# A change to a kernel

A Trainium2 kernel in raw Bass. Each change is traced through the code before it is run; then its result is given, and at the end why.

## The inputs

From the reference program:

~~~python
D_MODEL = 2048
BATCH = 1
SEQ = 256
DEPTH = 1
RET_HEADS = 4
RET_HEAD_DIM = 256
RET_WIDTH = RET_HEADS * RET_HEAD_DIM
RET_CHUNK = 128
RET_ROPE_THETA = 10000.0
MOBA_HEADS = 8
MOBA_HEAD_DIM = 128
MOBA_WIDTH = MOBA_HEADS * MOBA_HEAD_DIM
MOBA_BLOCK = 256
MOBA_TOPK = 3
MOBA_Q_CHUNK = 64
ROPE_THETA = 500000.0
ROT_DIM = MOBA_HEAD_DIM // 4
D_FF = 5632
CONV_WIDTH = 3
EPS = 1e-6
IN_SIZES = (RET_WIDTH, RET_WIDTH, RET_WIDTH, RET_WIDTH,
            MOBA_WIDTH, MOBA_WIDTH, MOBA_WIDTH,
            D_MODEL, D_MODEL)
IN_TOTAL = sum(IN_SIZES)
BRANCH_WIDTH = 1024
N_BRANCH = 3
A_HEADS = 8
A_KV_HEADS = 2
A_HEAD_DIM = 128
A_WIDTH = A_HEADS * A_HEAD_DIM
IDX_HEADS = 16
IDX_DIM = 64
TOPK_MAX = 256
IDX_SCALE = (IDX_DIM ** -0.5) * (IDX_HEADS ** -0.5)
A_SCALE = A_HEAD_DIM ** -0.5
B_HEADS = 8
B_Q_RANK = 512
B_KV_RANK = 256
B_NOPE = 128
B_ROPE = 64
B_QK_DIM = B_NOPE + B_ROPE
B_V = 128
B_WIDTH = B_HEADS * B_V
B_SCALE = B_QK_DIM ** -0.5
ROPE_THETA_2 = 10000.0
def setup_inputs(seed=0):
    out = dict(first_inputs(seed))
    for name, value in second_inputs(seed + 1).items():
        if name != "x":
            out[name + "_2"] = value
    return out
def setup_inputs(seed=0):
    import zlib
    import numpy as np
    out = dict(_drawn_inputs(seed))
    spreads = {}
    factors = {'ret_norm_w': 3.061,
     'conv_b': 6.304,
     'norm_g_2': 5.932,
     'mem_norm_g_2': 8.0,
     'a_q_norm_g_2': 8.0,
     'a_k_norm_g_2': 8.0,
     'b_q_lat_norm_g_2': 8.0,
     'b_kv_lat_norm_g_2': 8.0,
     'b_q_norm_g_2': 8.0,
     'b_k_norm_g_2': 8.0,
     'c_q_norm_g_2': 8.0,
     'c_k_norm_g_2': 8.0}
    for name, (base, spread) in spreads.items():
        noise = np.random.default_rng([zlib.crc32(name.encode()), seed]).standard_normal(out[name].shape)
        drawn = base * np.exp(spread * noise) if base else spread * noise
        out[name] = __import__('jax').numpy.asarray(drawn.astype(out[name].dtype))
    for name, factor in factors.items():
        out[name] = (out[name] * factor).astype(out[name].dtype)
    return out
~~~

## The kernel

This version passes the check below. Parts that the changes do not touch are left out, as marked.

~~~python
from contextlib import ExitStack
import concourse.bass as bass
import numpy as np
from concourse import mybir
F32 = mybir.dt.float32
F32R = mybir.dt.float32r
I32 = mybir.dt.int32
ALU = mybir.AluOpType
ACT = mybir.ActivationFunctionType
AX_X = mybir.AxisListType.X
ds = bass.ds
P = 128
D = 2048
S = 256
T = S // P
FF = 5632
CH = 512
GK = 2
KT = D // P
# ... lines 20 to 24 left out
W = 1024
# ... lines 26 to 29 left out
FT = CH // P
NFT = 2 * FF // P
CAUS = 3 * P
# ... lines 33 to 49 left out
MOBA0, RET0, C0, A0, B0, HEADS = 0, 8, 12, 16, 24, 28
# ... lines 51 to 57 left out
NPAR = _columns(PAR, ("attn", KT), ("ffn", KT), ("norm2", KT), ("mem", KT), ("ret", 8), ("aq", 1), ("ak", 1),
                ("lat", 6), ("cq", 2), ("ck", 2), ("bqn", 1), ("bkn", 1), ("brope", 128), ("conv", 4 * NFT), ("rel", 32))
CON = {}
NCON = _columns(CON, ("ident", P), ("eps", 32), ("half", 32), ("mask", CAUS), ("rcos", S), ("rsin", S),
                ("mcos", 64), ("msin", 64), ("freq", 32), ("lo", 1), ("hi", 1), ("hpi", 1))
def make_constants():
    c = np.zeros((P, NCON + 4 * CAUS), np.float32)
# ... lines 65 to 71 left out
    decay = np.zeros((P, 4, CAUS))
# ... lines 73 to 101 left out
class At:
    def __init__(self, base, i=0, per=0):
        self.base, self.i, self.per = base, i, per
    def count(self, k=0):
        return self.base + k + self.i * self.per if self.per else self.base + k
    def slot(self, k):
        return (self.base + k) % RING
    def turn(self, k):
        n = (self.base + k) // RING
        return n + self.i * (self.per // RING) if self.per else n
class Chain:
    def __init__(self, wait, sem):
        self.wait, self.sem, self.total, self.k, self.i, self.per = wait, sem, 0, 0, 0, 0
# ... lines 115 to 126 left out
def build(nc, x_in, mem_in, w_stream, params, final_w, pos_pack, constants, out):
    with ExitStack() as ctx:
# ... lines 129 to 138 left out
        KB = 1024
# ... lines 140 to 143 left out
        PA = sb("PA", [P, T, 4096], F32, at_pa)
        PAC = sb("PAC", [P, 8, T, CH], F32, at_pa)
        PB = sb("PB", [P, T, D], F32, at_pb)
        ROWS = sb("ROWS", [P, T, D], F32, at_pa)
        MEMR = sb("MEMR", [P, T, D], F32, at_pa + 16 * KB)
        HROWS = sb("HROWS", [P, KT // 2, S], F32, at_pa + 24 * KB)
        MEMT = sb("MEMT", [P, KT, 2, S], F32R, at_pb)
        MEMX = sb("MEMX", [P, KT, S], F32, at_pa)
# ... lines 152 to 156 left out
        KVB = sb("KVB", [P, T, 2048], F32, at_u0)
        U = [sb("U0", [P, 8, 2, S], F32R, at_u0), sb("U1", [P, 8, 2, S], F32R, at_u1),
# ... lines 159 to 161 left out
        FU = sb("FU", [P, FT, S + 2], F32, at_u1)
# ... lines 163 to 165 left out
        DECAY = sb("DECAY", [P, 4, CAUS], F32, at_u2 + 8 * KB)
        CKV = sb("CKV", [P, T, 2 * W], F32, at_sgx)
        JUNK = sb("JUNK", [P, T, D], F32, at_u1)
        MT = sb("MT", [P, KT, S], F32, at_u1)
        BIAS = sb("BIAS", [P, REL_HEADS, CAUS], F32, at_u2)
        BIASL = sb("BIASL", [P, REL_HEADS, CAUS], F32, at_u1)
# ... lines 172 to 177 left out
        QK = sb("QK", [P, 2, T, 256], F32, at_x)
        QKT = sb("QKT", [P, 2, 2, S], F32, at_x + 4 * KB)
        QKR = QKT[:].rearrange("p z c s -> p (z c s)").rearrange("p (z t c s) -> p z t c s", z=2, t=T, c=2)
        SC = sb("SC", [P, 512], F32, at_x + 8 * KB)
        PR = sb("PR", [P, 512], F32, at_x + 10 * KB)
        PT = sb("PT", [P, 512], F32, at_x + 12 * KB)
        OF = sb("OF", [P, T, 256], F32, at_x + 14 * KB)
        VH = sb("VH", [P, 2, T, P], F32, at_u2 + 14 * KB)
        OFT = sb("OFT", [P, 2, S], F32, at_u2 + 14 * KB)
# ... lines 187 to 193 left out
        BSC = sb("BSC", [P, 2, CAUS], F32, at_x + 12 * KB)
        BTMP = sb("BTMP", [P, 256], F32, at_x + 15 * KB)
        BPR = sb("BPR", [P, 2, CAUS], F32, at_sgx + 8 * KB)
        BPT = sb("BPT", [P, 2, CAUS], F32, at_sgx + 11 * KB)
# ... lines 198 to 220 left out
        PS = ctx.enter_context(nc.psum_tensor("PS", [P, 8, 512], F32))
# ... lines 222 to 229 left out
        def rows_turned(br, h):
            return br is RET or br is CMEM and not isinstance(h, int)
# ... lines 232 to 283 left out
        probs = sem("probs")
        probs_scaled = sem("probs_scaled")
        v_copied = sem("v_copied")
        pt_done = sem("pt_done")
        pt_ready = sem("pt_ready")
# ... lines 289 to 311 left out
        x_stored = sem("x_stored")
        x_back = sem("x_back")
        idx_fixed = sem("idx_fixed")
        idx_tr = sem("idx_tr")
        idx_ready = sem("idx_ready")
        idx_dots = sem("idx_dots")
        idx_relu = sem("idx_relu")
        idx_sum = sem("idx_sum")
        sel_ready = sem("sel_ready")
        a_ms = sem("a_ms")
        bq_sq = sem("bq_sq")
        bk_sq = sem("bk_sq")
        bq_ms = sem("bq_ms")
        bk_ms = sem("bk_ms")
        lat_ms = sem("lat_ms")
        lat_rstd = sem("lat_rstd")
        lat_rows = sem("lat_rows")
        half_done = sem("half_done")
        out_ready = sem("out_ready")
        out_stored = sem("out_stored")
        dve_chain = sem("dve_chain")
        pool_chain = sem("pool_chain")
        act_chain = sem("act_chain")
        pool_held = sem("pool_held")
        block = ctx.enter_context(nc.Block())
        MOBA = dict(d=[128], causal=True, dv=128, scale=128 ** -0.5, u=1)
# ... lines 338 to 343 stand in the diff
        def pairs_ahead(q):
            return [k for k in range(2 * q + 2 if q else 0, 2 * q + 4) if k < KT]
        PAIRS = 8
        TOPK_AT = 2 * PAIRS + 2
        HALF = KT // 2
        def h3_tiles(p):
            return range(2 * p - 18, 2 * p - 16) if 9 <= p < 13 else ()
        TURNED = NCH - 1
        DVE_MEM0 = 3
        POOL_SPLITS = NCH * GW + 1
        last_tiles = [12, 13, 14, 15]
        @block.sync
        def _(sp):
            stream = w_stream.rearrange("g p (k n) -> g p k n", k=GK)
            def load(g, g_index, slot):
                sp.dma_start(RAW[:, slot], stream[g_index].rearrange("g p k n -> (g p) k n")).then_inc(raw_landed[slot], 16)
            half = CH // 2
            sp.dma_start(X[:, :, 0:half], rows(x_in)[:, :, 0:half]).then_inc(x_begun, 16)
            sp.dma_start(X[:, :, half:CH], rows(x_in)[:, :, half:CH]).then_inc(x_first[0], 16)
            for g in range(1, RING):
                load(g, ds(g, 1), g)
                for c in ((), (1,), (), (2, 3))[g]:
                    cols = slice(c * CH, (c + 1) * CH)
                    sp.dma_start(X[:, :, cols], rows(x_in)[:, :, cols]).then_inc(x_first[c], 16)
            with sp.Fori(1, GROUPS // RING) as r:
                for s in range(RING):
# ... lines 370 to 375 left out
        def _(pool):
            def hold(sem, value):
                pool.wait_ge(sem, value)
                pool.sem_inc(pool_held, 1)
            ch = Chain(hold, pool_chain)
            link = ch.link
            def rstd(n, ready, done_sem, value, ms=MS):
# ... lines 383 to 385 left out
                if done_sem is None:
# ... lines 387 to 481 left out
            link(pool.tensor_copy(QK[:, 1, :, 0:64], PAC[:, 7, :, IK]))
            pool.tensor_copy(QK[:, 1, :, 64:P], PAC[:, 7, :, IK]).then_inc(idx_fixed, 1)
            with pool.Fori(0, 2) as i:
                for p in range(4):
                    hold(idx_tr, At(1 + p, i, 4).count())
                    src = PAC[:, ds(i + 5, 1), :, p * P:(p + 1) * P].rearrange("p a t d -> p (a t) d")
                    pool.tensor_copy(QK[:, 0, :, 0:P], src).then_inc(idx_fixed, 1)
# ... lines 489 to 499 left out
            with pool.Fori(0, 2) as kv:
                for r in range(4):
                    hold(qk_tr, At(A0 + r, kv, 4).count(1))
                    q = PAC[:, ds(kv, 1), :, r * P:(r + 1) * P].rearrange("p a t d -> p (a t) d")
                    if r == 0:
                        pool.tensor_tensor(QK[:, 1, :, 0:P], PAC[:, 2, :, ds(kv * P, P)],
# ... lines 506 to 537 left out
        def _(pe):
# ... lines 539 to 575 left out
            def transposes(name, src, ks):
                for k in ks:
# ... lines 578 to 580 left out
                    for t in range(T):
                        ins = pe.transpose(PS[:, 4 + at % 4, t * P:(t + 1) * P], src[:, t, k * P:(k + 1) * P], ident)
                    ins.then_inc(tr_done, 1)
            def as_it_arrives(name, src):
                def before(q):
# ... lines 586 to 588 left out
                    transposes(name, src, pairs_ahead(q))
# ... lines 590 to 592 left out
                pe.wait_ge(qk_fixed, H.count(1))
                pe.wait_ge(head_out, H.count(1))
                for a in range(parts):
                    for c, n in enumerate(br["d"]):
                        for t in range(T):
                            ins = pe.transpose(PS[0:n, 4 + a, c * S + t * P:c * S + (t + 1) * P],
                                               QK[:, a, t, c * P:c * P + n], ident)
                ins.then_inc(qk_tr, 1)
            def head_scores(br, H):
                pe.wait_ge(qkt_ready, H.count(1))
                last = len(br["d"]) - 1
                if br is RET:
                    for s, cols in enumerate((slice(0, S), slice(S, CAUS))):
                        for c in range(2):
                            ins = pe.matmul(PS[:, 6, cols], QKR[:, 1, s, c, :], QKR[:, 0, s:T, c, :],
                                            start=c == 0, stop=c == last)
                    ins.then_inc(scores, 1)
                    pe.sem_inc(pt_done, 1)
                    return
                col = 0
                for t in range(T):
                    keys = (t + 1) * P if br["causal"] else S
                    for c, n in enumerate(br["d"]):
                        q, k = QKT[0:n, 0, c, t * P:(t + 1) * P], QKT[0:n, 1, c, 0:keys]
                        if br is CMEM:
                            q, k = QKR[:, 0, t, c, :], QKR[:, 1, :, c, :]
# ... lines 619 to 624 stand in the diff
                    ins = pe.transpose(PS[:, 7, b * P:(b + 1) * P], PR[:, b * P:(b + 1) * P], ident)
                ins.then_inc(pt_done, 1)
            def moba_probs(H, M):
                pe.wait_ge(probs_scaled, M.count(1))
                head_probs(MOBA, H)
            def moba_output(H, M, r):
                pe.wait_ge(v_copied, M.count(1))
                pe.wait_ge(head_out, H.count(1))
                pe.wait_ge(pt_ready, H.count(1))
                pe.matmul(PS[:, 4, 0:S], VH[:, r, 0], PT[:, 0:S], start=True, stop=False)
                ins = pe.matmul(PS[:, 4, P:S], VH[:, r, 1], PT[:, S:CAUS], start=False, stop=True)
                ins.then_inc(ot_done, 1)
                pe.sem_inc(pv_done, 1)
            def head_values(br, H, v):
                pe.wait_ge(pt_ready, H.count(1))
                dv = br["dv"]
                blocks = ([[0], [1, 2]] if br["causal"] else [[0, 1], [2, 3]])
                for t in range(T):
                    for s, b in enumerate(blocks[t]):
                        ins = pe.matmul(PS[:, 4, t * dv:(t + 1) * dv], PT[:, b * P:(b + 1) * P], v(s),
                                        start=s == 0, stop=s == len(blocks[t]) - 1)
                ins.then_inc(pv_done, 1)
            def head_output(br, H):
                pe.wait_ge(o_rows, H.count(1))
                for c in range(br["dv"] // P):
                    for t in range(T):
                        ins = pe.transpose(PS[:, 5, c * S + t * P:c * S + (t + 1) * P], OF[:, t, c * P:(c + 1) * P], ident)
                ins.then_inc(ot_done, 1)
            def head_steps(br, H, v, at=(0, 1, 3, 4, 6), parts=2):
                return dict(zip(at, (lambda: head_transpose(br, H, parts), lambda: head_scores(br, H), lambda: head_probs(br, H),
                                     lambda: head_values(br, H, v), lambda: head_output(br, H))))
            pe.sem_inc(qk_tr, 1)
            pe.sem_inc(idx_tr, 1)
            pe.sem_inc(bias_done, 2)
# ... lines 659 to 691 left out
            def moba_step(i, p):
                for r in range(2):
                    H = At(MOBA0 + r, i, 2)
                    if p - 8 * r == 3:
                        pe.wait_ge(qk_tr, H.count(2))
                        pe.sem_inc(qkt_ready, 1)
                        head_scores(MOBA, H)
                    elif p - 8 * r == 6:
                        moba_probs(H, At(r, i, 2))
                    elif p - 8 * r == 7:
                        moba_output(H, At(r, i, 2), r)
            product_loop("ret_proj", 4, [(GD, HT)] * 2, moba_step)
            def ret_step(i, p):
                H = At(RET0, i, 1)
                st = head_steps(RET, H, lambda s: PA[:, s, ds(i * 256 + 2 * W, 256)], (None, 6, None, 7, None))
                if p == 6:
                    pe.wait_ge(head_out, H.count(1))
                    pe.wait_ge(qk_tr, H.count(2))
                    pe.sem_inc(qkt_ready, 1)
                if p in st:
                    st[p]()
# ... lines 713 to 736 left out
            pe.sem_inc(tr_done, FT * TURNED)
# ... lines 738 to 778 left out
            def h2_rest(q):
                pe.wait_ge(tr_lo, TR["h2"] + 2 * q + 2)
                if q == GD - 1:
                    pe.sem_inc(tr_done, HALF)
# ... lines 783 to 785 left out
            with pe.Fori(0, FB - 1) as b:
# ... lines 787 to 792 left out
                def chunk_free(c):
                    if c == 0:
                        pe.wait_ge(down_added, At(4, b, 4).count())
                    elif c == 2:
                        pe.wait_ge(up_turned, At(3, b, 2).count())
                    elif c == 3:
# ... lines 799 to 803 left out
            def last_free(c):
                if c == 0:
                    pe.wait_ge(down_added, 4 * FB)
                elif c == 1:
                    pe.wait_ge(up_turned, 2 * FB)
                elif c == 3:
# ... lines 810 to 817 left out
            def h3_rest(p):
                if p < GD:
                    pe.wait_ge(tr_lo, TR["h3"] + 2 * p + 2)
                if p == GD - 1:
                    pe.sem_inc(tr_done, HALF)
            products("c_proj", [(GD, HT)] * 2, 0, None, h3_rest)
            product_loop("c_proj", 2, [(GD, HT)] * 2, first=1)
            def c_step(i, p):
                H = At(C0, i, 1)
                st = head_steps(CMEM, H, lambda s: CKV[:, s, ds(i * 256 + W, 256)], (None, 9, 11, 12, 14))
                if p == 9:
                    pe.wait_ge(head_out, H.count(1))
                if p in st and not (p == 14 and rows_turned(CMEM, i)):
                    st[p]()
            product_loop("a_proj", 3, [(GD, HT)] * 2, c_step)
            for m, cols in ((0, CH), (1, LASTA)):
                product(At(GROUP0["a_proj"] + 6 * GD), At(PROD0["a_proj"] + 6 + m), m * GD, GD, HT,
                        lambda p: c_step(3, p), None, cols)
            def index_step(_, p):
                if p % 2 and p // 2 < PAIRS:
                    pe.wait_ge(idx_fixed, p // 2 + 2)
                    if p == 1:
                        for t in range(T):
                            pe.transpose(PS[:, 5, t * P:(t + 1) * P], QK[:, 1, t, 0:P], ident)
                    for t in range(T):
                        ins = pe.transpose(PS[:, 4, t * P:(t + 1) * P], QK[:, 0, t, 0:P], ident)
                    ins.then_inc(idx_tr, 1)
                elif p % 2 == 0 and 0 < p // 2 <= PAIRS:
                    k = p // 2 - 1
                    pe.wait_ge(idx_ready, k + 1)
                    pe.wait_ge(idx_relu, k + 1)
                    for j in range(2):
                        q = slice(64 * j, 64 * j + 64)
                        pe.matmul(PS[:, 6 + j, 0:P], QKT[q, 0, 0, 0:P], QKT[q, 1, 0, 0:P], start=True, stop=True)
                        ins = pe.matmul(PS[:, 6 + j, P:CAUS], QKT[q, 0, 0, P:S], QKT[q, 1, 0, :], start=True, stop=True)
                    ins.then_inc(idx_dots, 1)
            products("b_proj", [(GD, HT)] * 3, 0, index_step)
            def latent_tiles(_, p):
                if 3 <= p < 6:
                    pe.wait_ge(lat_rows, 1)
# ... lines 858 to 864 stand in the diff
            products("gates_b0", [(GD, HT)], 0, latent_tiles)
            pe.wait_ge(tr_lo, TR["lat"] + 6)
            product_loop("merge_c", 2, [(GD, HT), (GW, U[0])] * 2, a_step)
            g0, n0 = GROUP0["b_up"], PROD0["b_up"]
            for c in range(3):
                product(At(g0), At(n0 + c), 2 * c, 2, LATT)
            for c in range(4):
                product(At(g0), At(n0 + 3 + c), 6 + c, 1, LATT[:, 4:6])
            def pair_transpose(H):
                pe.wait_ge(qk_fixed, H.count(1))
                pe.wait_ge(head_out, H.count(1))
                for a in range(2):
                    for r in range(2):
                        for t in range(T):
                            pe.transpose(PS[:, 4 + a, r * S + t * P:r * S + (t + 1) * P], BN[:, a, r, t, :], ident)
                for a in range(2):
                    for t in range(T):
                        ins = pe.transpose(PS[:, 6, a * S + t * P:a * S + (t + 1) * P],
                                           BQK[:, 8 + a * T + t], ident)
                ins.then_inc(qk_tr, 1)
            def pair_scores(H):
                pe.wait_ge(qkt_ready, H.count(1))
                pe.wait_ge(head_out, H.count(1))
                cols = (slice(0, P), slice(P, CAUS))
                for r in range(2):
                    for t in range(T):
# ... lines 891 to 898 left out
            def pair_probs(H):
                pe.wait_ge(probs, H.count(1))
# ... lines 901 to 903 left out
                ins.then_inc(pt_done, 1)
            def pair_values(H, i):
                pe.wait_ge(pt_ready, H.count(1))
# ... lines 907 to 919 left out
            def b_step(i, p):
# ... lines 921 to 923 left out
                elif p == 4:
                    pair_scores(H)
                elif p == 7:
                    pair_probs(H)
                elif p == 8:
                    pair_values(H, i)
                elif p == 10:
# ... lines 931 to 937 left out
            pe.sem_inc(tr_done, FT * TURNED)
# ... lines 939 to 958 left out
        def _(act):
# ... lines 960 to 966 left out
            def evacuate(n, end, dst):
                act.wait_ge(group_used, end)
                pair = 2 * (n.base % 2)
                act.activation(dst, PS[:, pair:pair + 2, :], ACT.Copy).then_inc(prod_free, 1)
            def evacuations(name, g, i, p, per_iter, dst, func=ACT.Copy, inv=None):
                if p % GD == GD - 1:
# ... lines 973 to 976 left out
                    o = dst(i * (per_iter * CH) + c * CH if n.per else c * CH)
                    if inv is not None:
# ... lines 979 to 985 left out
            def project(name, iters, dst, steps=None, links=0, first=0, func=ACT.Copy):
                with act.Fori(first, iters) as i:
                    ch.enter(i, links)
                    g = At(GROUP0[name], i, 2 * GD)
                    for p in range(2 * GD):
                        split(g, p + RING)
                        evacuations(name, g, i, p, 2, dst, func, XR[:, 0:T] if name in ("moba_proj", "ret_proj", "gates_ret") else None)
# ... lines 993 to 995 left out
            def mean_squares(pairs, scale, done, junk=None):
                for n, (src, acc) in enumerate(pairs):
                    o = junk if junk is not None else PS[:, 4:8, :].rearrange("p b n -> p (b n)")
                    ins = act.activation(o, src, ACT.Square, scale=scale, accum_out=acc)
# ... lines 1000 to 1006 left out
            def transposed(name, dst, ks, gain):
                for k in ks:
                    at = TR[name] + k
                    act.wait_ge(tr_done, at + 1)
                    act.activation(dst[:, k, 0, :], PS[:, 4 + at % 4, 0:S], ACT.Copy,
                                   scale=par(gain, k) if gain else 1.0).then_inc(tr_hi, 1)
            def head_transpose(br, H, gains, parts=2):
                act.wait_ge(qk_tr, H.count(2))
                for a in range(parts):
                    whole = len(set(br["d"])) == 1 and not gains
                    for c, n in enumerate([P] if whole else br["d"]):
                        w = S * len(br["d"]) if whole else S
                        dst = QKT[:, a].rearrange("p c s -> p (c s)")[0:n, c * S:c * S + w]
                        ins = act.activation(dst, PS[0:n, 4 + a, c * S:c * S + w], ACT.Copy,
# ... lines 1021 to 1029 left out
            def head_exp(br, H, M):
                act.wait_ge(maxima, M.count(1))
                cut = P if br["causal"] else S
                end = CAUS if br["causal"] else 2 * S
                act.activation(PR[:, 0:cut], SC[:, 0:cut], ACT.Exp, bias=NM[:, 0:1], accum_out=RS[:, 0:1])
                act.activation(PR[:, cut:end], SC[:, cut:end], ACT.Exp, bias=NM[:, 1:2], accum_out=RS[:, 1:2]).then_inc(probs, 1)
            def head_probs(br, H):
                act.wait_ge(pt_done, H.count(1))
                n = CAUS if br["causal"] else 512
                act.activation(PT[:, 0:n], PS[:, 7, 0:n], ACT.Copy).then_inc(pt_ready, 1)
            def head_output(br, H, h):
                act.wait_ge(ot_done, H.count(1))
                nd = br["dv"] // P
                bank = 4 if br is MOBA else 5
                for c in range(nd):
                    dst = U[br["u"]][:, ds(h * nd + c, 1), 0, :]
                    src = OFT[:, c:c + 1] if rows_turned(br, h) else PS[:, bank:bank + 1, c * S:(c + 1) * S]
                    ins = act.activation(dst, src, ACT.Copy,
                                         scale=par("ret", h * nd + c) if br is RET else 1.0)
# ... lines 1049 to 1054 left out
            def head_steps(br, H, M, h, gains=None, at=(0, 1, 3, 6), parts=2):
                return dict(zip(at, (lambda: head_transpose(br, H, gains, parts), lambda: head_exp(br, H, M),
                                     lambda: head_probs(br, H), lambda: head_output(br, H, h))))
            act.dma_start(PARAM[:, 0:KT], params[:, 0:KT]).then_inc(attn_loaded, 16)
            act.dma_start(RAW[:, 0], w_stream.rearrange("g p (k n) -> g p k n", k=GK)[0]).then_inc(raw_landed[0], 16)
            act.sem_inc(prod_free, 2)
            act.wait_ge(warm_ready, 1)
            act.activation(JK[:, 0:2], JK[:, 0:2], ACT.Copy)
            act.sem_inc(bias_copied, 1)
            act.sem_inc(bias_stored, 16)
            act.sem_inc(idx_relu, 1)
# ... lines 1066 to 1107 left out
            def moba_step(i, p):
                for r in range(2):
                    st = head_steps(MOBA, At(MOBA0 + r, i, 2), At(r, i, 2), i * 2 + r, None, (None, 3, 6, 7))
                    if p - 8 * r in st:
                        st[p - 8 * r]()
# ... lines 1113 to 1139 left out
            def ret_step(i, p):
                H = At(RET0, i, 1)
                if p == 7:
                    act.wait_ge(pv_done, H.count(1))
                    mean_squares([(PS[:, 4, t * 256:(t + 1) * 256], MS[:, t:t + 1]) for t in range(T)], 1 / 16.0, o_ms, PR[:, 0:256])
                elif p == 11:
# ... lines 1146 to 1211 left out
            def taps(u, feature, blk):
                act.wait_ge(up_turned, u.count(1))
                if blk is not None:
# ... lines 1215 to 1298 left out
            def c_step(i, p):
# ... lines 1300 to 1303 left out
                st = head_steps(CMEM, At(C0, i, 1), At(8, i, 1), i, None, (None, 10, 11, 15 if rows_turned(CMEM, i) else 14))
                if p in st:
                    st[p]()
            def c_block(i):
                g = At(GROUP0["a_proj"], i, 2 * GD)
                for p in range(2 * GD):
                    split(g, p + RING)
                    if p % GD == GD - 1:
                        c = p // GD
                        dst = PAC[:, ds(i * 2 + c, 1)].rearrange("p a t n -> p (a t) n")
                        evacuate(At(PROD0["a_proj"] + c, i, 2), g.count(p + 1), dst)
# ... lines 1315 to 1321 left out
            squares = [(PAC[:, h // 4, t, h % 4 * P:(h % 4 + 1) * P], MST[:, 0, t, h:h + 1]) for h in range(8) for t in range(T)]
            squares += [(PAC[:, 2, t, h * P:(h + 1) * P], MST[:, 1, t, h:h + 1]) for h in range(2) for t in range(T)]
            def index_step(p):
# ... lines 1325 to 1329 left out
                elif p % 2 == 0 and 0 < p // 2 <= PAIRS:
# ... lines 1331 to 1333 left out
                    act.activation(SC[:, 0:CAUS], PS[:, 6, 0:CAUS], ACT.Relu)
                    act.activation(PR[:, 0:CAUS], PS[:, 7, 0:CAUS], ACT.Relu).then_inc(idx_relu, 1)
                elif p == TOPK_AT:
                    act.activation(PAC[:, 3:5], PAC[:, 3:5], ACT.Silu).then_inc(gate_ready, 1)
                elif p > TOPK_AT:
                    for src, acc in squares[4 * (p - TOPK_AT - 1):4 * (p - TOPK_AT)]:
                        link(act.activation(JK[:, 0:P], src, ACT.Square, scale=P ** -0.5, accum_out=acc))
            def latent_squares(t):
                act.activation(JUNK[:, t, 0:512], PB[:, t, 0:512], ACT.Square, scale=512 ** -0.5, accum_out=MS[:, t:t + 1])
                act.activation(JUNK[:, t, 512:768], PAC[:, 7, t, KV_LAT], ACT.Square, scale=1 / 16.0, accum_out=MS[:, 2 + t:3 + t])
                return act.activation(JUNK[:, t, 768:832], PAC[:, 7, t, KPE], ACT.Square, scale=192 ** -0.5,
                                      accum_out=MS[:, 4 + t:5 + t])
            act.wait_ge(prod_free, 2 + PROD0["b_proj"])
            for p in range(3 * GD):
                g = At(GROUP0["b_proj"])
                split(g, p + RING)
                if p == 9:
                    act.wait_ge(prod_free, 2 + PROD0["b_proj"] + 1)
                    latent_squares(0)
                if p == 11:
                    latent_squares(1).then_inc(lat_ms, 1)
                evacuations("b_proj", g, 0, p, 3, lambda c: PB[:, :, c + (PB_Z - CH if c else 0):c + (PB_Z if c else CH)])
                index_step(p)
            act.sem_inc(a_ms, 1)
            def gates_b(name, chunk, count, steps=None):
                for p in range(count * GD):
                    split(At(GROUP0[name]), p + RING)
                    evacuations(name, At(GROUP0[name]), 0, p, count, lambda c: gate_chunk(chunk * CH + c), ACT.Sigmoid)
                    if steps:
                        steps(p)
            def latent_steps(p):
                if p == 2:
                    act.activation(PB[:, :, PB_Z:PB_Z + W], PB[:, :, PB_Z:PB_Z + W], ACT.Silu).then_inc(gate_ready, 1)
                elif 3 <= p < 6:
                    transposed("lat", LATT, [2 * p - 6, 2 * p - 5], "lat")
# ... lines 1369 to 1375 stand in the diff
            g0, n0 = GROUP0["b_up"], PROD0["b_up"]
            scale = 192 ** -0.5
            def square_q(c):
                act.wait_ge(prod_free, 2 + n0 + c + 1)
                cols = slice(c * CH, (c + 1) * CH)
                return act.activation(SQQ[:, :, cols], QB[:, :, cols], ACT.Square, scale=scale)
            def square_k(c):
                act.wait_ge(prod_free, 2 + n0 + 3 + c + 1)
                src = KVB[:, :, c * CH:(c + 1) * CH].rearrange("p t (h d) -> p t h d", h=2)[:, :, :, 0:P]
                return act.activation(SQK[:, :, 2 * c:2 * c + 2, :], src, ACT.Square, scale=scale)
            for p in range(10):
                split(At(g0), p + RING)
                if p == 0:
                    act.wait_ge(head_out, A0 + 8 + 1)
                    act.wait_ge(prod_free, 2 + n0)
                if p < 6 and p % 2:
                    evacuate(At(n0 + p // 2), g0 + p + 1, QB[:, :, p // 2 * CH:(p // 2 + 1) * CH])
                if p in (2, 4):
                    square_q(p // 2 - 1)
                if p >= 6:
                    evacuate(At(n0 + 3 + p - 6), g0 + p + 1, KVB[:, :, (p - 6) * CH:(p - 5) * CH])
                if p == 6:
                    square_q(2).then_inc(bq_sq, 1)
                if p > 6:
                    square_k(p - 7)
            square_k(3).then_inc(bk_sq, 1)
            gates_b("gates_b1", 1, 1)
            def b_step(i, p):
# ... lines 1404 to 1408 left out
                elif p == 2:
# ... lines 1410 to 1413 left out
                elif p == 5:
                    act.wait_ge(maxima, At(20, i, 1).count(1))
                    for t, cols in enumerate((slice(0, P), slice(P, CAUS))):
# ... lines 1417 to 1419 left out
                    ins.then_inc(probs, 1)
                elif p == 7:
                    act.wait_ge(pt_done, H.count(1))
                    act.activation(BPT[:], PS[:, 4:6, 0:CAUS], ACT.Copy).then_inc(pt_ready, 1)
                elif p == 10:
# ... lines 1425 to 1452 left out
        def _(dve):
# ... lines 1454 to 1465 left out
            def scaled_rows(dst, src, t, gain=None, cols=slice(0, D), inv=MS):
                if gain is None:
                    return dve.tensor_scalar(dst[:, t, cols], src[:, t, cols], inv[:, t:t + 1], None, ALU.mult)
                return dve.scalar_tensor_tensor(out=dst[:, t, cols], in0=src[:, t, cols], scalar=MS[:, t:t + 1],
# ... lines 1470 to 1476 left out
            def transposed(name, dst, ks, gain):
                for k in ks:
                    at = TR[name] + k
                    dve.wait_ge(tr_hi, at + 1)
                    hi, ps = dst[:, k, 0, :].bitcast(F32), PS[:, 4 + at % 4, 0:S]
                    if gain:
                        ins = dve.scalar_tensor_tensor(out=dst[:, k, 1, :], in0=ps, scalar=par(gain, k), in1=hi,
                                                       op0=ALU.mult, op1=ALU.subtract)
                    else:
                        ins = dve.tensor_tensor(dst[:, k, 1, :], ps, hi, ALU.subtract)
                    ins.then_inc(tr_lo, 1)
            def rows_turn_half(n, parts):
                dve.wait_ge(norm_rows, n)
                for m in parts:
                    a, b = m // 4, m % 4
                    src = ROWS[32 * a:32 * a + 32].rearrange("p t (k d) -> p t k d", k=KT)[:, :, HALF:KT, 32 * b:32 * b + 32]
                    dst = HROWS[32 * b:32 * b + 32].rearrange("p k (t s) -> p t k s", t=T)[:, :, :, 32 * a:32 * a + 32]
                    ins = dve.transpose(dst, src)
# ... lines 1495 to 1501 left out
            def head_scores(br, H, M, h):
                dve.wait_ge(scores, H.count(1))
                if br is RET:
                    dve.tensor_tensor(PT[:, 0:CAUS], PS[:, 6, 0:CAUS], DECAY[:, ds(h, 1), :].rearrange("p a n -> p (a n)"),
                                      ALU.mult).then_inc(pt_ready, 1)
                    dve.sem_inc(probs, 1)
                    return
                if br["causal"]:
                    mask = BIAS[:, ds(h, 1), :].rearrange("p a n -> p (a n)") if br is ASP else con("mask")
                    link(dve.scalar_tensor_tensor(out=SC[:, 0:CAUS], in0=PS[:, 6, 0:CAUS], scalar=br["scale"], in1=mask,
                                                  op0=ALU.mult, op1=ALU.add))
                    cut, end = P, CAUS
# ... lines 1514 to 1518 left out
            def head_values(br, H, gate):
                dv = br["dv"]
                if br is RET:
                    dve.wait_ge(o_rstd, At(H.base - RET0, H.i, H.per).count(1))
                    inv = MS
                else:
                    dve.wait_ge(probs, H.count(1))
                    link(dve.reciprocal(RI[:], RS[:]))
                    inv = RI
                dve.wait_ge(pv_done, H.count(1))
                if dv > P:
                    dve.wait_ge(ot_done, H.count())
                for t in range(T):
                    o, ps = OF[:, t, 0:dv], PS[:, 4, t * dv:(t + 1) * dv]
                    if gate is None:
                        ins = dve.tensor_scalar(o, ps, inv[:, t:t + 1], None, ALU.mult)
                    else:
                        ins = dve.scalar_tensor_tensor(out=o, in0=ps, scalar=inv[:, t:t + 1], in1=gate(t),
                                                       op0=ALU.mult, op1=ALU.mult)
                ins.then_inc(o_rows, 1)
            def moba_turn(H, a0):
                dve.wait_ge(qk_fixed, H.count(1))
                for a in (a0, a0 + 1):
                    for b in range(4):
                        src = QK[32 * a:32 * a + 32, :, :, 32 * b:32 * b + 32]
                        dst = QKT[32 * b:32 * b + 32, :, 0, :].rearrange("p z (t s) -> p z t s", t=T)[:, :, :, 32 * a:32 * a + 32]
                        ins = dve.transpose(dst, src)
                if a0:
                    ins.then_inc(qk_tr, 1)
            def moba_scale(H):
                dve.wait_ge(probs, H.count(1))
                link(dve.reciprocal(RI[:], RS[:]))
# ... lines 1551 to 1556 stand in the diff
                for a in (a0, a0 + 1):
                    for b in range(4):
                        src = OF[32 * a:32 * a + 32].rearrange("p t (c d) -> p t c d", c=2)[:, :, :, 32 * b:32 * b + 32]
                        dst = OFT[32 * b:32 * b + 32].rearrange("p c (t s) -> p t c s", t=T)[:, :, :, 32 * a:32 * a + 32]
                        ins = dve.transpose(dst, src)
                if a0:
                    ins.then_inc(ot_done, 1)
            def head_output(br, H, h):
                dve.wait_ge(ot_hi, H.count(1))
                nd = br["dv"] // P
                bank = 4 if br is MOBA else 5
                for c in range(nd):
                    u = U[br["u"]]
                    hi, lo = u[:, ds(h * nd + c, 1), 0, :].bitcast(F32), u[:, ds(h * nd + c, 1), 1, :]
                    ps = OFT[:, c:c + 1] if rows_turned(br, h) else PS[:, bank:bank + 1, c * S:(c + 1) * S]
                    if br is RET:
                        ins = dve.scalar_tensor_tensor(out=lo, in0=ps, scalar=par("ret", h * nd + c), in1=hi,
                                                       op0=ALU.mult, op1=ALU.subtract)
                    else:
                        ins = dve.tensor_tensor(lo, ps, hi, ALU.subtract)
                ins.then_inc(head_out, 1)
            def head_steps(br, H, M, h, gate=None, at=(1, 4, 6)):
                return dict(zip(at, (lambda: head_scores(br, H, M, h), lambda: head_values(br, H, gate),
                                     lambda: head_output(br, H, h))))
            dve.memset(JK[:, 0:2], 0.0)
            dve.memset(U[1][:, 0, :, :].bitcast(F32), 0.0).then_inc(warm_ready, 1)
# ... lines 1583 to 1591 left out
            for s, n in ((head_out, 1), (dist_used, 1), (idx_sum, 1), (down_added, 4)):
                dve.sem_inc(s, n)
# ... lines 1594 to 1623 left out
            def moba_block(i, more):
                for p in range(2 * GD):
# ... lines 1626 to 1630 left out
                    elif s == 4:
                        moba_scale(H)
                    elif s == 7:
# ... lines 1634 to 1643 left out
            def ret_turn(H, a):
                dve.wait_ge(qk_fixed, H.count(1))
                src, dst = [tile.rearrange("p z u s -> p (z u s)").rearrange("p (n s) -> p n s", s=P) for tile in (QK[:], QKT[:])]
                for b in range(4):
                    ins = dve.transpose(dst[32 * b:32 * b + 32, :, 32 * a:32 * a + 32], src[32 * a:32 * a + 32, :, 32 * b:32 * b + 32])
# ... lines 1649 to 1687 left out
            def ret_step(i, p):
# ... lines 1689 to 1691 left out
                st = head_steps(RET, H, None, i, lambda t: PA[:, t, ds(i * 256 + 3 * W, 256)], (5, 8, 11))
                if p in st:
                    st[p]()
# ... lines 1695 to 1697 left out
            def bias_step(i, p):
# ... lines 1699 to 1708 left out
                dve.sem_inc(dist_used, 1)
# ... lines 1710 to 1715 left out
            def up_chunk(name, merged, chunks, c, between=None):
# ... lines 1717 to 1727 left out
                dve.sem_inc(prod_free, 1)
            def merged_turn(merged, chunks, c):
                for a in range(4):
                    for b in range(4):
                        src = merged[32 * a:32 * a + 32].rearrange("p t (k d) -> p t k d", k=KT)[:, :, FT * c:FT * c + FT, 32 * b:32 * b + 32]
                        dst = MT[32 * b:32 * b + 32].rearrange("p k (t s) -> p t k s", t=T)[:, :, FT * c:FT * c + FT, 32 * a:32 * a + 32]
                        ins = dve.transpose(dst, src)
# ... lines 1735 to 1757 left out
            def turn_memory(a, b):
                src = MEMR[32 * a:32 * a + 32].rearrange("p t (k d) -> p t k d", k=KT)[:, :, :, 32 * b:32 * b + 32]
                dst = MEMX[32 * b:32 * b + 32].rearrange("p k (t s) -> p t k s", t=T)[:, :, :, 32 * a:32 * a + 32]
                dve.transpose(dst, src).then_inc(mem_turned, 1)
# ... lines 1762 to 1790 left out
            def up_turn(u, end, parts):
                dve.wait_ge(group_used, end)
                bank = 0 if u.base % 2 else 2
                for a in parts:
                    for c in range(4):
                        src = PS[32 * a:32 * a + 32, bank:bank + 2, :].rearrange("p t (f d) -> p t f d", f=FT)[:, :, :, 32 * c:32 * c + 32]
                        dst = FU[32 * c:32 * c + 32, :, 2:S + 2].rearrange("p f (t s) -> p t f s", t=T)[:, :, :, 32 * a:32 * a + 32]
                        ins = dve.transpose(dst, src)
# ... lines 1799 to 1869 left out
            dve.sem_inc(x_done, 1)
# ... lines 1871 to 1892 left out
            def mem_turn(H, a):
                dve.wait_ge(qk_fixed, H.count(1))
                src = QK[32 * a:32 * a + 32].rearrange("p z t d -> p (z t d)").rearrange("p (n s) -> p n s", s=P)
                dst = QKR.rearrange("p z t c s -> p (z t c) s")
                for b in range(4):
                    ins = dve.transpose(dst[32 * b:32 * b + 32, :, 32 * a:32 * a + 32], src[:, :, 32 * b:32 * b + 32])
                if a == 3:
                    ins.then_inc(qk_tr, 1)
            def c_block(i):
                turned = rows_turned(CMEM, i)
                st = head_steps(CMEM, At(C0, i, 1), At(8, i, 1), i, lambda t: PB[:, t, ds(i * 256 + W, 256)],
                                (9, 12, 15 if turned else 14))
                for p in range(2 * GD):
# ... lines 1906 to 1908 left out
                    if p in st:
                        st[p]()
# ... lines 1911 to 1919 left out
            halves = [(0, slice(0, P)), (1, slice(P, CAUS))]
            def topk_round(r):
                src = left
                if r == 0:
                    src = masked
                    link(dve.tensor_tensor(masked[:, 0:CAUS], PT[:, 0:CAUS], con("mask"), ALU.add))
                for t, cols in halves:
                    ins = dve.max(M8[:, t, :], src[:, cols])
                link(ins)
                for t, cols in halves:
                    ins = dve.match_replace(left[:, cols], M8[:, t, :], src[:, cols], TAKEN)
                link(ins)
            link(dve.memset(PT[:, 0:CAUS], 0.0))
            dve.wait_ge(prod_free, 2 + PROD0["b_proj"])
            for p in range(3 * GD):
                split(At(GROUP0["b_proj"]), p + RING)
                if p % 2 and 3 <= p < TOPK_AT:
                    k = (p - 3) // 2
                    dve.wait_ge(idx_relu, k + 2)
                    for j, src in enumerate((SC, PR)):
                        for t, cols in halves:
                            w = PAC[:, 7, t, IW + 2 * k + j:IW + 2 * k + j + 1]
                            ins = dve.scalar_tensor_tensor(out=PT[:, cols], in0=src[:, cols], scalar=w, in1=PT[:, cols],
                                                           op0=ALU.mult, op1=ALU.add)
                        link(ins)
                    dve.sem_inc(idx_sum, 1)
                if p == TOPK_AT - 2:
                    dve.wait_ge(lat_rstd, 1)
                    for t in range(T):
                        dve.tensor_scalar(PB[:, t, 0:512], PB[:, t, 0:512], MS[:, t:t + 1], None, ALU.mult)
                        dve.tensor_scalar(PB[:, t, PB_KV], PAC[:, 7, t, KV_LAT], MS[:, 2 + t:3 + t], None, ALU.mult)
                    dve.tensor_copy(PB[:, :, PB_KPE], PAC[:, 7, :, KPE]).then_inc(lat_rows, 1)
                if p >= TOPK_AT:
                    topk_round(p - TOPK_AT)
            for p in range(GD):
                split(At(GROUP0["gates_b0"]), p + RING)
                if p < 2:
                    topk_round(3 * GD - TOPK_AT + p)
                if p == 2:
                    link(dve.tensor_scalar(left[:, 0:CAUS], left[:, 0:CAUS], TAKEN, -1.0, ALU.is_equal, ALU.add))
                    link(dve.scalar_tensor_tensor(out=SC[:, 0:CAUS], in0=left[:, 0:CAUS], scalar=-NEG, in1=con("mask"),
                                                  op0=ALU.mult, op1=ALU.add))
                if 3 <= p < 6:
                    transposed("lat", LATT, [2 * p - 6, 2 * p - 5], "lat")
                if p in (5, 6):
                    half = BIAS[:, (p - 5) * 4:(p - 4) * 4]
                    dve.tensor_tensor(half, half, SC[:, 0:CAUS].unsqueeze(1).broadcast_to([P, REL_HEADS // 2, CAUS]),
                                      ALU.add).then_inc(sel_ready, 1)
            dve.wait_ge(sel_ready, 2)
            dve.wait_ge(gate_ready, 3)
            def a_step(i, p):
                r = p // 6
                def gate(t):
                    return PAC[:, ds(i + 3, 1), t, r * P:(r + 1) * P].rearrange("p a d -> p (a d)")
# ... lines 1974 to 1979 stand in the diff
                if p == 6:
                    dve.wait_ge(bq_sq, 1)
                    dve.tensor_reduce(MST[:, 0].rearrange("p t h -> p (t h)"), SQQ[:].rearrange("p t (h d) -> p (t h) d", d=192),
                                      AX_X, ALU.add).then_inc(bq_ms, 1)
            dve.wait_ge(bk_sq, 1)
            dve.tensor_reduce(MST[:, 1].rearrange("p t h -> p (t h)"), SQK[:].rearrange("p t h d -> p (t h) d"),
                              AX_X, ALU.add).then_inc(bk_ms, 1)
            for p in range(GD):
                split(At(GROUP0["gates_b1"]), p + RING)
            dve.wait_ge(gate_ready, 4)
            def pair_turn(H, h):
                if h == 0:
                    dve.wait_ge(qk_fixed, H.count(1))
                a = h // 2
                for b in range(h % 2 * 2, h % 2 * 2 + 2):
                    ins = dve.transpose(BQT[32 * b:32 * b + 32].rearrange("p n (t s) -> p (n t) s", t=T)[:, :, 32 * a:32 * a + 32],
                                        BQK[32 * a:32 * a + 32, :, 32 * b:32 * b + 32])
                if h == 7:
                    ins.then_inc(qk_tr, 1)
            def b_step(i, p):
                H = At(B0, i, 1)
                own, ahead = not (isinstance(i, int) and i == 0), not (isinstance(i, int) and i == NCH - 1)
                if own and p < 2:
                    pair_turn(H, 6 + p)
                if ahead and 7 <= p < 11:
                    for h in ((0, 1), (2,), (3, 4), (5,))[p - 7]:
                        pair_turn(At(B0 + 1, i, 1), h)
                if p == 4:
                    dve.wait_ge(scores, H.count(1))
                    link(dve.scalar_tensor_tensor(out=BSC[:], in0=PS[:, 6:8, 0:CAUS], scalar=192 ** -0.5,
                                                  in1=con("mask").unsqueeze(1).broadcast_to([P, 2, CAUS]), op0=ALU.mult, op1=ALU.add))
                    dve.tensor_reduce(BNM[:, 0], BSC[:, :, 0:P], AX_X, ALU.max, negate=True)
                    dve.tensor_reduce(BNM[:, 1], BSC[:, :, P:CAUS], AX_X, ALU.max, negate=True).then_inc(maxima, 1)
                elif p == 8:
                    dve.wait_ge(probs, H.count(1))
# ... lines 2015 to 2022 left out
                elif p == 10:
# ... lines 2024 to 2034 left out
            for p in range(POOL_SPLITS - NCH * GW, NCH * GD):
# ... lines 2036 to 2045 left out
                elif p % GD == GD - 1:
                    link(residual("out2", p))
                    dve.sem_inc(prod_free, 1)
                    dve.sem_inc(out_ready, 1)
# ... lines 2050 to 2052 left out
def lay_out(x):
# ... lines 2054 to 2108 left out
    par("aq", columns(x["a_q_norm_g_2"]))
    par("ak", columns(x["a_k_norm_g_2"]))
# ... lines 2111 to 2145 left out
~~~

## The check

Each version is built for the chip and then run in the instruction-level simulator with its race detector on. The run must end, and the outputs must be finite and agree with the reference within bounds. A version can fail by a data race, a semaphore race, a deadlock, NaN or inf, wrong values, a read of memory that it has not written, or a refusal by the build. The simulator fills memory that was never written with NaN and refuses most reads of bytes that still belong to an earlier tile. The race detector takes semaphore waits and drains, with what follows from them, as order. Queue order serves between TensorE's matmuls and transposes, except in the row-tile case below; on another engine it does not order a compute instruction's write after an earlier compute instruction's read, whatever the distance. It also counts as data races, when nothing orders them, two engines on one PSUM bank and 32-partition quadrant, reads included; two matmuls from different row tiles of one tiling mode into one bank and quadrant; and two Pool instructions in which different Q7 cores both read or both write the same 16 partitions, the cores being counted from each operand's start partition. A wait on an engine's compute instruction covers its earlier compute instructions. Most reads of SBUF or PSUM bytes last written under another tensor's name are refused, padding included.

## Change 1, to the kernel above

~~~diff
--- before.py
+++ after.py
@@ -338,6 +338,7 @@
         RET = dict(d=[128, 128], causal=True, dv=256, scale=None, u=0)
         CMEM = dict(d=[128, 128], causal=False, dv=256, scale=256 ** -0.5, u=0)
         ASP = dict(d=[128], causal=True, dv=128, scale=128 ** -0.5, u=1)
+        TURNED_PROBS = [ASP, ]
         TR = {"h1": 0, "merged1": 16, "h2": 32, "h3": 48, "lat": 64, "merged2": 70}
         BIAS_AT = (3, 5, 8, 11, 13, 15)
         SPLIT_FIRST = (1, 1, 2, 3, 4, 6, 8, 11)
@@ -619,6 +620,8 @@
                         ins = pe.matmul(PS[:, 6, col:col + keys], q, k, start=c == 0, stop=c == last)
                     col += keys
                 ins.then_inc(scores, 1)
+                if br in TURNED_PROBS:
+                    pe.sem_inc(pt_done, 1)
             def head_probs(br, H):
                 pe.wait_ge(probs, H.count(1))
                 for b in range(3 if br["causal"] else 4):
@@ -858,7 +861,7 @@
                     transposes("lat", PB, [2 * p - 6, 2 * p - 5])
             def a_step(i, p):
                 r = p // 6
-                st = head_steps(ASP, At(A0 + r, i, 4), lambda s: PAC[:, 2, s, ds(i * P + 256, P)], (0, 1, 3, 4, 5),
+                st = head_steps(ASP, At(A0 + r, i, 4), lambda s: PAC[:, 2, s, ds(i * P + 256, P)], (0, 1, None, 4, 5),
                                 1 if r else 2)
                 if p - 6 * r in st:
                     st[p - 6 * r]()
@@ -1369,7 +1372,7 @@
             gates_b("gates_b0", 0, 1, latent_steps)
             def a_step(i, p):
                 r = p // 6
-                st = head_steps(ASP, At(A0 + r, i, 4), At(12 + r, i, 4), i * 4 + r, ("aq", "ak"), (0, 1, 3, 5), 1 if r else 2)
+                st = head_steps(ASP, At(A0 + r, i, 4), At(12 + r, i, 4), i * 4 + r, ("aq", "ak"), (0, 1, None, 5), 1 if r else 2)
                 if p - 6 * r in st:
                     st[p - 6 * r]()
             merge("merge_c", 2, 2, 0, a_step)
@@ -1551,6 +1554,15 @@
                 dve.tensor_scalar(PR[:, 0:P], PR[:, 0:P], RI[:, 0:1], None, ALU.mult)
                 dve.tensor_scalar(PR[:, P:CAUS], PR[:, P:CAUS], RI[:, 1:2], None, ALU.mult).then_inc(probs_scaled, 1)
                 dve.sem_inc(o_rows, 1)
+            def probs_turn(H, n, quarters):
+                dve.wait_ge(probs, H.count(1))
+                for a in quarters:
+                    for b in range(4):
+                        src = PR[32 * a:32 * a + 32, 0:n].rearrange("p (n s) -> p n s", s=P)[:, :, 32 * b:32 * b + 32]
+                        dst = PT[32 * b:32 * b + 32, 0:n].rearrange("p (n s) -> p n s", s=P)[:, :, 32 * a:32 * a + 32]
+                        ins = dve.transpose(dst, src)
+                if 3 in quarters:
+                    ins.then_inc(pt_ready, 1)
             def rows_turn(H, a0):
                 dve.wait_ge(o_rows, H.count(1))
                 dve.wait_ge(head_out, H.count(1))
@@ -1974,6 +1986,8 @@
                 st = head_steps(ASP, At(A0 + r, i, 4), At(12 + r, i, 4), i * 4 + r, gate, (1, 4, 5))
                 if p - 6 * r in st:
                     st[p - 6 * r]()
+                elif p - 6 * r in (2, 3):
+                    probs_turn(At(A0 + r, i, 4), CAUS, (0, 1) if p - 6 * r == 2 else (2, 3))
             merge("merge_c", 2, 2, MERGED["merged2"], 4 * 2, a_step)
             for p in range(10):
                 split(At(GROUP0["b_up"]), p + RING)
~~~

### Trace

1. The hunks, in order.
   - `TURNED_PROBS = [ASP, ]`: a Python list of head dicts, used at build time.
   - PE `head_scores`: `if br in TURNED_PROBS: pe.sem_inc(pt_done, 1)`; touches semaphore `pt_done`.
   - PE `a_step`: the tuple becomes `(0, 1, None, 4, 5)`, so `head_probs` (PR into PS bank 7, `pt_done`) is dropped.
   - ACT `a_step`: `(0, 1, None, 5)`, so the copy of bank 7 into PT and its `pt_ready` increment are dropped.
   - DVE `probs_turn`: 32x32 transposes from PR to PT, wait on `probs`, increment of `pt_ready`.
   - DVE `a_step`: an `elif` at steps 2 and 3 calls `probs_turn`.

2. Transpose indices of `probs_turn`. n = CAUS = 384 gives 3 blocks of 128. For a=0, b=0 the source is PR[0:32, 3 blocks, 0:32] and the destination PT[0:32, 3 blocks, 0:32]. For a=1, b=2 source partitions 32:64, columns 64:96 go to partitions 64:96, columns 32:64. For a=3, b=3 both sides are 96:128. Quarters (0, 1) then (2, 3) cover all 16 pairs, and the increment comes once, on the last. Shapes are [32, 3, 32], fp32, SBUF to SBUF. The Trainium skill gives the VectorE transpose as 32x32 blocks, so a 128x128 transpose needs exactly this placement of blocks. The result equals the old three PE transposes.

3. Does DVE read PR before it is whole? `dve.wait_ge(probs, H.count(1))` matches the second exp's `.then_inc(probs, 1)`, and a wait on an instruction covers the earlier first exp. Does ACT overwrite PR for the next head too soon? Its `act.wait_ge(maxima, M.count(1))` is met by DVE's next `head_scores`, issued after the transposes, which it therefore covers. Ordered.

4. Does DVE overwrite PT while PE still reads it for the previous head? DVE's `head_values` at step 4 does `dve.wait_ge(pv_done, H.count(1))`, so by step 2 of the next head that read is done. For the first ASP head PT was last read in `topk_round(0)` inside `link(...)`. Readers wait on `pt_ready` at PE step 4, and DVE increments it at step 3. No gap here.

5. Progress in `a_step`: DVE at step 2 waits on ACT's step 1 exp, which needs DVE's step 1 maxima and PE's step 1 scores. All lie one step back, so no cycle shows in the printed lines. A key of `None` in the dicts never equals `p - 6 * r`; for r = 0..3 the steps 2 and 3 are in no DVE `st`.

6. Waits lost with the removed blocks: PE loses its wait on `probs`, but `pt_ready` from DVE carries it. ACT loses `pt_done`; its next QKT write follows `act.wait_ge(qk_tr, H.count(2))`, which covers the earlier PE score matmuls when it stems from the PE transposes. That closes.

7. Which branches satisfy `br in TURNED_PROBS`? Python's `in` tests identity or equality, and the branches are plain dicts. `ASP = dict(d=[128], causal=True, dv=128, scale=128 ** -0.5, u=1)`. `MOBA = dict(d=[128], causal=True, dv=128, scale=128 ** -0.5, u=1)`. Every key and value is the same, so `MOBA == ASP` is true and `MOBA in TURNED_PROBS` is true. RET returns earlier; CMEM differs in `d`, `causal`, `dv` and more. The kernel's other tests use `br is ...`, which keep the two apart; this one does not.

8. Does MOBA reach that line? PE `moba_step` at `p - 8 * r == 3` calls `head_scores(MOBA, H)`, which is not RET and runs to the end. So it now adds `pe.sem_inc(pt_done, 1)`. At step 6 `moba_probs` still calls `head_probs(MOBA, H)`, whose last transpose has `.then_inc(pt_done, 1)`. Each MOBA head gives two increments where the counts assume one.

9. First trip, i = 0, r = 0: H = At(0, 0, 2), `H.count(1)` = 1. At PE step 3 `pt_done` becomes 1 after the scores are issued. ACT's MOBA tuple `(None, 3, 6, 7)` still puts `head_probs` at step 6: `act.wait_ge(pt_done, 1)`, then `act.activation(PT[:, 0:n], PS[:, 7, 0:n], ACT.Copy)`. The wait is met by the step 3 increment. Meanwhile PE at step 6 waits on `probs_scaled` from DVE and only then writes PS bank 7.

10. Is there another order between that ACT read and PE's transposes? ACT's step 6 wait was only `pt_done`; `maxima` at step 3 precedes the DVE scaling, and DVE scaling precedes the transposes. The other ACT waits before it, in `split` and the evacuation, concern groups and products; those lines are partly left out, but a group count at step 6 cannot cover transposes PE issues within or after its own step 6. So PE writes and ACT reads bank 7, all quadrants, unordered. The skill's PSUM page says two engines in one bank and quadrant must be kept apart by a semaphore.

11. Later trips: the second head has `H.count(1)` = 2, which is already reached by the first head's transposes, so the slack grows: 8 surplus increments after MOBA. RET and CMEM follow; CMEM's ACT wait on `pt_done` is met early too. No wait becomes unreachable, so a hang does not follow. Bank 7 was written earlier by the row transposes (`4 + at % 4`) in columns 0 to 255, so in those columns the early read is not of unwritten memory as such. PT would hold stale or partial data, giving wrong values behind the race.

12. Ranking. The ASP turning itself closes at each place tried. The equality of `MOBA` and `ASP` releases ACT's copy of bank 7 too early in the first MOBA head, well before any ASP step. That is a PSUM access unordered with PE's writes on every schedule. A semaphore race report over the surplus increments is possible, but increments all come from PE, and the unordered bank access is the direct fault. The forecast is a data race.

Verdict before the run: it fails with a data race (chance of passing: 4 in 100).

### Result

The version failed with a data race.

~~~text
PsumBankConflict: PSUM bank conflict (core 0): Activation READ(PS) and the earlier PE WRITE(PS) both use PSUM bank 7, partitions 0-31, and nothing orders them: the earlier instruction is PE instruction #708 and engine Activation is only synchronized with PE instructions through #705.
Prior Instruction I-1701 :  PE Matmult out=[dt.float32@PS_set+3840:[[4096, 128], [1, 128]]] in=[dt.float32@CONST_111_set:[[1251, 128], [1, 128]], dt.float32@PR_90_set+256:[[512, 128], [1, 128]]] start_tensor_calc=True stop_tensor_calc=True is_transpose=True tile_size=(128, 128) tile_position=(0, 0)  update:S[pt_done]++1
Current Instruction I-8096 : ACT Activation wait:S[pt_done]>=R[Activation_tmp_8069] out=[dt.float32@PT_91_set:[[512, 128], [1, 384]]] in=[dt.float32@PS_set+3584:[[4096, 128], [1, 384]], 0, 1, 0] func=ActivationFunctionType.Copy  update:S[pt_ready]++1
~~~

## Trying a fix

Steps 7 to 9 found it: `MOBA == ASP` adds a `pt_done` increment. The message's write at PS+3840 is block 2 of bank 7, PE #708; ACT's 384-column read at PS+3584 is ordered only through #705. The test in `head_scores` must compare identity.

~~~diff
--- before.py
+++ after.py
@@ -621,5 +621,5 @@
                     col += keys
                 ins.then_inc(scores, 1)
-                if br in TURNED_PROBS:
+                if any(br is b for b in TURNED_PROBS):
                     pe.sem_inc(pt_done, 1)
             def head_probs(br, H):
~~~

With identity, MOBA and CMEM heads again add one `pt_done` each, at their last transpose, so ACT's bank 7 copy waits for it. ASP heads add theirs after the scores and keep the totals for the later pairs. The remaining risk is the ASP turning, which the first failure hid: PR, PT and `pt_ready` now depend on `probs_turn`. Its waits close in the printed lines, so a pass is likely. Chance of passing: 88 in 100.

The patched version passed the check.

The run confirms that, with the identity test, ACT's bank 7 copy is ordered after MOBA's transposes, and that the turned ASP probabilities pass the check; the patched version was not run on a chip. The patch cures the fault and gives up nothing of the change. In the forecast's "MOBA and CMEM heads again add one", the word "again" fits only MOBA: `CMEM` differs from `ASP` in `d`, so each of its heads added one before the patch too.

## Why change 1 failed

Python's `in` on a list also accepts an equal item, and `MOBA` and `ASP` are built with the same contents, so MOBA's `head_scores` took the new branch. The Trainium skill's PSUM page has two engines on one bank and quadrant kept apart by a semaphore. Before the change, the only increment that a MOBA head gave `pt_done` came from its last transpose, so ACT's wait covered all three. By that page a chip is exposed as well: overlapping accesses raise an error and spoil data, and an early copy could take old probabilities (not run).

The trace in hindsight. The forecast of a data race was right. Step 7 decided it, and steps 8 to 10 carried it to ACT's early read. The recount agrees with step 11: MOBA occupies heads 0 to 7, so 8 surplus increments, and the second head's count of 2 is reached when the first head's transposes finish. Step 10 set aside the waits in `split` and the evacuation, which are partly left out; the message settles that doubt. The passing result bears out steps 2 to 6 for the checker, since the turned ASP probabilities stay unchanged in the patched version. The semaphore race that step 12 called possible rests on the same surplus, which the patched version does not have.

To carry over. When a change selects configuration dicts by list membership, compare the contents of all of them: `in` also accepts an equal item, so a twin such as `MOBA` takes the branch too. Where a twin exists, test identity, or count the increments that the twin now gives each semaphore against its waits.
